# A change to a kernel

A Trainium2 kernel in raw Bass. Each change is traced through the code before it is run; then its result is given, and at the end why.

## The inputs

From the reference program:

~~~python
D_MODEL = 1024
BATCH = 1
SEQ = 512
DEPTH = 2
N_A = DEPTH // 2
N_B = DEPTH - N_A
N_HEADS = 16
HEAD_DIM = D_MODEL // N_HEADS
CONV_W = 31
FFN_DIM = 2816
FFN_CONV_W = 3
PLE_DIM = 256
Q_BLOCK = 128
LN_EPS = 1e-5
DN_ALPHA = (2.0 * DEPTH) ** 0.25
DN_BETA = (8.0 * DEPTH) ** -0.25
DEPTH_2 = 1
HEAD_DIM_2 = 64
ROPE_DIM = HEAD_DIM_2 // 4
ROPE_THETA = 500000.0
DIFF_HEADS = 4
DIFF_V_DIM = 2 * HEAD_DIM_2
NSA_HEADS = 8
NSA_KV_HEADS = 2
NSA_GROUP = NSA_HEADS // NSA_KV_HEADS
N_BRANCH = 3
CMP_BLOCK = 32
CMP_STRIDE = 16
CMP_HIDDEN = 4 * HEAD_DIM_2
SEL_BLOCK = 64
SEL_TOP_N = 16
WINDOW = 512
D_FF = 2816
SEL_Q_CHUNK = 64
MIX_WIDTH = DIFF_HEADS * DIFF_V_DIM + NSA_HEADS * HEAD_DIM_2
IN_SIZES = (DIFF_HEADS * 2 * HEAD_DIM_2, DIFF_HEADS * 2 * HEAD_DIM_2, DIFF_HEADS * DIFF_V_DIM,
            NSA_HEADS * HEAD_DIM_2) + (NSA_KV_HEADS * HEAD_DIM_2,) * 6 + (NSA_HEADS * N_BRANCH,)
IN_WIDTH = sum(IN_SIZES)
EPS = 1e-6
NEG_INF = -1e30
FORCE_SCORE = 1e9
def setup_inputs(seed=0):
    out = dict(first_inputs(seed))
    for name, value in second_inputs(seed + 1).items():
        if name != "x":
            out[name + "_2"] = value
    return out
def setup_inputs(seed=0):
    import zlib
    import numpy as np
    out = dict(_drawn_inputs(seed))
    spreads = {}
    factors = {'a_pw1_b': 4.302,
     'a_ln_g': 4.801,
     'a_ln_b': 4.452,
     'ffn_conv_b': 6.452,
     'lambda_k2_2': 40.875,
     'cmp_pe_k_2': 25.554,
     'a_pw2_b': 3.458}
    for name, (base, spread) in spreads.items():
        noise = np.random.default_rng([zlib.crc32(name.encode()), seed]).standard_normal(out[name].shape)
        drawn = base * np.exp(spread * noise) if base else spread * noise
        out[name] = jnp.asarray(drawn.astype(out[name].dtype))
    for name, factor in factors.items():
        out[name] = (out[name] * factor).astype(out[name].dtype)
    return out
~~~

## The kernel

This version passes the check below. Parts that the changes do not touch are left out, as marked.

~~~python
from contextlib import ExitStack
import concourse.bass as bass
from concourse import mybir
F32 = mybir.dt.float32
F32R = mybir.dt.float32r
BF16 = mybir.dt.bfloat16
ACT = mybir.ActivationFunctionType
ALU = mybir.AluOpType
AX_X = mybir.AxisListType.X
P = 128
S = 512
D = 1024
KT = D // P
# ... lines 14 to 21 stand in the diff
LN_EPS = 1e-5
RMS_EPS = 1e-6
ALPHA = 4.0 ** 0.25
NEG = -1e30
SLOTS = 4
LEAD = SLOTS - 1
CMP_BLOCK = 32
CMP_STRIDE = 16
NC = S // CMP_STRIDE - 1
# ... lines 31 to 44 left out
NCHUNKS = 0
for _n, _k in COUNTS:
    CHUNK[_n] = NCHUNKS
    NCHUNKS += _k
PARAMS = [("pw1_ba", KT), ("pw1_bg", KT), ("dw_w", KT * CONV_W), ("dw_b", KT), ("aln_g", KT), ("aln_b", KT),
# ... lines 50 to 104 left out
def build_block(nc, ws, xT, pT, params, consts, rope, w1, out):
    with ExitStack() as ctx:
        def sb(name, shape, dt=F32):
            return ctx.enter_context(nc.sbuf_tensor(name, shape, dt))
        def sem(name):
            return ctx.enter_context(nc.semaphore(name))
        def overlay(specs):
            with ExitStack() as sub:
                return [sub.enter_context(nc.sbuf_tensor(n, s, d)) for n, s, d in specs]
        raw, = overlay([("raw", [P, SLOTS, 1024], F32)])
        wL = sb("wL", [P, SLOTS, 1024], F32R)
        wH = sb("wH", [P, SLOTS, 1024], F32R)
        xf = sb("xf", [P, KT, S])
        xH = sb("xH", [P, KT, S], F32R)
        x_squares, = overlay([("x_squares", [P, KT, S], F32)])
        xL = sb("xL", [P, KT, S], F32R)
        tmp = sb("tmp", [P, 10, S])
        rstd = sb("rstd", [P, S])
        par = sb("par", [P, NPAR])
        con = sb("con", [P, NCON])
        bcon = sb("bcon", [P, 3 * P], BF16)
        tri = sb("tri", [P, 2, P], F32R)
        vturn0 = sb("vturn0", [P, S])
        st = sb("st", [P, 160])
# ... lines 129 to 137 stand in the diff
            ("lg", [P, 2, SCORE_COLS], F32), ("spH", [P, 2, SCORE_COLS], F32R),
            ("spL", [P, 2, SCORE_COLS], F32R), ("aT", [P, 2, SCORE_COLS], F32)])
        _, pf, pH, pL = overlay([("pgap", [P, 18944], F32), ("pf", [P, 2, S], F32), ("pH", [P, 2, S], F32R),
                                 ("pL", [P, 2, S], F32R)])
        common = [("ropeT", [P, 2, S], F32), ("ksT", [P, S], F32), ("kwT", [P, S], F32), ("vsN", [P, QT, P], F32),
                  ("vwN", [P, QT, P], F32), ("gN", [P, QT, 24], F32), ("kcC", [P, 32], F32), ("vcC", [P, P], F32)]
        (ropeT, ksT, kwT, vsN, vwN, gN, kcC, vcC, w1b, kcvc, blk_v, hid, hidT) = overlay(common + [
            ("w1b", [P, 2, PAIRS * CMP_HID], F32), ("kcvc", [P, 2, S], F32), ("blk_v", [P, PAIRS, 2, NC], F32),
            ("hid", [P, 2 * CMP_HID], F32), ("hidT", [P, 4, 2 * NC], F32)])
        (dqT, dkT, dvN, AT, pcT, pc_n, oN, oT, nqT) = overlay(
            [(n + "_", s, d) for n, s, d in common] + [
                ("dqT", [P, 2, S], F32), ("dkT", [P, 2, S], F32), ("dvN", [P, 2, QT, P], F32),
                ("AT", [P, 2, SCORE_COLS], F32), ("pcT", [P, QT, P], F32), ("pc_n", [P, 2, QT, NC], F32),
                ("oN", [P, QT, DIFF_HEADS * P], F32), ("oT", [P, 4, S], F32), ("nqT", [P, 2, S], F32)])[8:]
        flat = tmp[:].rearrange("p a b -> p (a b)")
# ... lines 153 to 156 left out
        ps = [ctx.enter_context(nc.psum_tensor(f"ps{i}", [P, 512], F32)) for i in range(8)]
        def pc(name, n=0, w=1):
            return par[:, bass.ds(PCOL[name] + n, w)]
        def cc(name, w=P):
            return con[:, CCOL[name]:CCOL[name] + w]
        identB, maskSB, maskCB = bcon[:, 0:P], bcon[:, P:2 * P], bcon[:, 2 * P:3 * P]
        in_loaded = sem("in_loaded")
        x_loaded = [sem(f"x_loaded{k}") for k in range(KT)]
        raw_loaded = [sem(f"raw_loaded{j}") for j in range(SLOTS)]
        high_ready = sem("high_ready")
        low_ready = sem("low_ready")
        chunk_done = sem("chunk_done")
# ... lines 169 to 172 left out
        src_ready = sem("src_ready")
# ... lines 174 to 179 left out
        rstd_ready = sem("rstd_ready")
        normed = sem("normed")
        affine = sem("affine")
        glu_sig = sem("glu_sig")
        glu_pad = sem("glu_pad")
# ... lines 185 to 190 stand in the diff
        res_scaled = sem("res_scaled")
        p_loaded = sem("p_loaded")
        p_high = sem("p_high")
        p_ready = sem("p_ready")
        ple_sig = sem("ple_sig")
# ... lines 196 to 252 left out
        def fp(ap):
            return ap.bitcast(F32)
        @block.sync
        def _(sp_e):
# ... lines 257 to 263 left out
            for c in range(2, SLOTS):
                sp_e.dma_start(raw[:, c, :], ws[c]).then_inc(raw_loaded[c], 16)
            def load(t, j):
                c = t * SLOTS + j
                sp_e.wait_ge(chunk_done, c - SLOTS + 1)
                sp_e.dma_start(raw[:, j, :], ws[bass.ds(c, 1)].rearrange("o p n -> (o p) n"))\
                    .then_inc(raw_loaded[j], 16)
            with sp_e.Fori(1, NCHUNKS // SLOTS) as t:
                for j in range(SLOTS):
                    load(t, j)
            for j in range(NCHUNKS % SLOTS):
                load(NCHUNKS // SLOTS, j)
            for n in range(KT):
                sp_e.wait_ge(updated, 16 + n + 1)
                sp_e.dma_start(out[n * P:n * P + P, :], xf[:, n, :]).then_inc(out_done, 16)
            sp_e.wait_ge(out_done, 16 * KT)
        @block.gpsimd
        def _(pool):
# ... lines 282 to 291 stand in the diff
                split(NCHUNKS // SLOTS, j)
        NORM = {n: i for i, n in enumerate(["conf", "mix0", "ffn0", "mix1", "ffn1", "ff1_pre", "ff1_post",
                                            "mix_pre", "mix_post", "ff2_pre", "ff2_post"])}
        def squares_of(name):
            return mixer_squares if name == "mix_post" else x_squares
        DIVIDING = {n: len([m for m in list(NORM)[:i] if not m.endswith("pre")]) for n, i in NORM.items()}
# ... lines 298 to 306 left out
        def _(pe):
            def three(bank, w, rh, rl, start, stop, c=None):
                slot, cols = w
                pe.matmul(bank, wH[:, slot, cols], rh, start=start, stop=False)
                pe.matmul(bank, wH[:, slot, cols], rl, start=False, stop=False)
                return pe.matmul(bank, wL[:, slot, cols], rh, start=False, stop=stop)
            def tile_product(bank, c, slot, rH=xH, rL=xL):
                pe.wait_ge(low_ready, c + 1)
                for k in range(KT):
                    mm = three(bank, (slot, slice(k * P, k * P + P)), rH[:, k, :], rL[:, k, :],
                               k == 0, k == KT - 1)
                mm.then_inc(chunk_done, 1)
            def first_pair(b0, b1, c, xname, norm=None):
                pe.wait_ge(low_ready, c + 2)
                for k in range(KT):
                    pe.wait_ge(x_ready, 8 * XV[xname] + k + 1)
                    cols = slice(k * P, k * P + P)
                    for i, b in enumerate((b0, b1)):
                        mm = three(b, ((c + i) % SLOTS, cols), xH[:, k, :], xL[:, k, :], k == 0, k == KT - 1)
                        if k == KT - 1:
                            mm.then_inc(chunk_done, 1)
                    if norm:
                        one_square(norm, k, 5)
            def full_product(name, nk, rH, rL, ready, ready_base, banks_free):
                c0 = CHUNK[name]
                def one_k(k, j, first=False, last=False):
# ... lines 333 to 343 left out
                    mm.then_inc(chunk_done, 1)
                before = 1 + (nk - 2) % SLOTS
                steps = (nk - 1 - before) // SLOTS
# ... lines 347 to 353 left out
            def mean_product(name, src):
                i = SRC[name]
                if src is xf:
# ... lines 357 to 359 left out
                    for n in range(2 * PAIRED, KT):
                        pe.wait_ge(src_ready, 8 * i + n + 1)
# ... lines 362 to 364 left out
                for n in range(KT):
                    pe.wait_ge(src_ready, 8 * i + n + 1)
# ... lines 367 to 371 left out
            def one_square(name, n, bank):
                pe.wait_ge(squared, 8 * NORM[name] + n + 1)
                pe.matmul(ps[bank][:], cc("mean"), sq[n % 2], start=n == 0, stop=n == KT - 1).then_inc(sumsq, 1)
            def post_sumsq(name):
                squares = squares_of(name)
                pe.wait_ge(src_ready, 8 * SRC[name] + 2)
# ... lines 378 to 390 left out
            def ffn(inst, xname, ple_tiles=0):
# ... lines 392 to 403 left out
                with pe.Fori(1, FT // 2) as t:
# ... lines 405 to 410 left out
            def ple(layer, xname):
# ... lines 412 to 415 left out
                for i, (kind, n) in enumerate(PLE_ORDER[2:]):
                    c = c0 + 2 + i
                    if kind == "gate":
                        if n >= 4:
                            pe.wait_ge(ple_sig, KT * layer + n - 3)
                        tile_product(ps[n % 4][:], c, c % SLOTS)
                        continue
                    pe.wait_ge(low_ready, c + 1)
                    if n:
                        pe.wait_ge(ple_mul, KT * layer + 4)
                    for m in range(4):
                        for k in range(2):
# ... lines 428 to 455 stand in the diff
            mean_product("mix0", xf)
            sumsq_product("mix0", 1)
            ple(0, "mix0")
            ffn(0, "mix0", KT)
            mean_product("ffn0", xf)
            sumsq_product("ffn0", 1)
            c0 = CHUNK["qkv"]
            def project(p, j, which):
                if which != 1 and p:
                    pe.wait_ge(q_free, p * 4 + (which + 1))
                elif p > 1:
                    pe.wait_ge(m_ready, p - 1)
                bank = 5 if p == 0 else 7 - which % 2
                tile_product(ps[bank][:], p * 3 + (c0 + which), (c0 + 3 * p + which) % SLOTS)
            def turn_values(p, j):
                pe.wait_ge(qkv_copied, p * 4 + 3)
                for kt in range(QT):
                    mm = pe.transpose(ps[7][:, kt * P:kt * P + P], vT[:, kt * P:kt * P + P], cc("ident"))
                mm.then_inc(vt_ready, 1)
            def scores(p, j, h):
                pe.wait_ge(qkv_copied, p * 4 + 2)
                r = slice(DH * h, DH * h + DH)
                for kt in range(QT):
                    b = ps[3 * h + TILE_BANK[kt]]
                    o = TILE_COL[kt]
                    pe.matmul(b[:, o:o + TILE_W[kt]], kT[r, j, kt * P:kt * P + P], qT[r, j, kt * P:S],
# ... lines 482 to 565 left out
            for i in range(2):
                pe.wait_ge(b7_read, USE["item", i] + 1)
                pe.matmul(ps[3 + i][:], cc("swap"), kcvc[:, i, :], start=True, stop=True).then_inc(swapped, 1)
# ... lines 569 to 732 left out
        def _(act):
            def load_p(layer):
                act.dma_start(pf[:], pT[layer].rearrange("(k p) t -> p k t", p=P)).then_inc(p_loaded, 16)
            def high(c, t=0):
                act.wait_ge(raw_loaded[c % SLOTS], t * 16 + 16 * (c // SLOTS + 1))
                act.activation(wH[:, c % SLOTS, :], raw[:, c % SLOTS, :], ACT.Copy).then_inc(high_ready, 1)
            def high_after(c, t=0):
                act.wait_ge(chunk_done, t * SLOTS + (c + 1))
                high(c + LEAD, t)
# ... lines 742 to 752 left out
            for n in range(KT):
                act.wait_ge(x_loaded[n], 16)
                act.activation(xH[:, n, :], xf[:, n, :], ACT.Copy).then_inc(x_high, 1)
# ... lines 756 to 759 left out
            act.activation(identB, cc("ident"), ACT.Copy).then_inc(const_ready, 1)
            act.activation(tri[:, 0, :], cc("negtri"), ACT.Copy).then_inc(const_ready, 1)
            act.activation(tri[:, 1, :], cc("negone"), ACT.Copy).then_inc(const_ready, 1)
            act.activation(maskSB, cc("maskS"), ACT.Copy).then_inc(const_ready, 1)
            act.activation(maskCB, cc("maskC"), ACT.Copy).then_inc(const_ready, 1)
            for n, f in (("ff1_post", 0.5), ("ff2_post", 0.5), ("subln", 1.0 - LAMBDA_INIT)):
                w = dict(PARAMS)[n]
                act.activation(pc(n, 0, w), pc(n, 0, w), ACT.Copy, scale=f).then_inc(const_ready, 1)
            def one_square(name, n, src):
# ... lines 769 to 771 left out
                act.activation(sq[n % 2], src[:, n, :], ACT.Square).then_inc(squared, 1)
# ... lines 773 to 776 left out
            def square_and_high(name, n):
                one_square(name, n, xf)
                act.activation(xH[:, n, :], xf[:, n, :], ACT.Copy, scale=pc(name, n)).then_inc(x_high, 1)
            def inverse_std(name, bank, eps):
# ... lines 781 to 784 left out
                act.activation(rstd[:], ps[bank][:], ACT.Ln, bias=cc("eps", 2)[:, eps:eps + 1]).then_inc(log_ready, 1)
                act.wait_ge(log_ready, i + 1)
                act.activation(rstd[:], rstd[:], ACT.Exp, scale=-0.5).then_inc(rstd_ready, 1)
            def layer_norm(name, src, g, b, before=None):
# ... lines 789 to 795 left out
                for n in range(KT + 2):
# ... lines 797 to 807 left out
                    if name != "conf":
                        if n < KT:
                            act.wait_ge(normed, 8 * DIVIDING[name] + n + 1)
                            act.activation(xH[:, n, :], src[:, n, :], ACT.Identity, bias=pc(b, n)).then_inc(x_high, 1)
# ... lines 812 to 818 left out
                    if n < KT:
# ... lines 820 to 823 left out
                        act.activation(cH[:, n, :], src[:, n, :], ACT.Copy).then_inc(affine, 1)
            def ple(layer):
                c0 = CHUNK[f"ple{layer}"]
                act.preload_act_table(ACT.Sigmoid)
                for i, (kind, n) in enumerate(PLE_ORDER):
                    act.wait_ge(chunk_done, c0 + i + 1)
                    if kind == "gate":
                        if n >= 4:
                            act.wait_ge(ple_free, KT * layer + n - 3)
                        act.activation(tmp[:, n % 4, :], ps[n % 4][:], ACT.Sigmoid).then_inc(ple_sig, 1)
                    high_after(c0 + i)
            def p_parts(layer):
                act.wait_ge(p_loaded, 16 * layer + 16)
                for k in range(2):
                    act.activation(pH[:, k, :], pf[:, k, :], ACT.Copy).then_inc(p_high, 1)
            def ffn(inst):
                c0 = CHUNK[f"gateup{inst}"]
                act.preload_act_table(ACT.Silu)
                with act.Fori(0, FT // 2) as t:
                    for j in range(2):
                        f = t * 2 + j
                        high_after(c0 + 2 * j, t)
                        if inst < 2:
                            act.wait_ge(h_made, t * 2 + (24 * inst + j + 1))
                            act.activation(tmp[:, j, :], ps[2 * j][:], ACT.Identity,
                                           scale=pc(f"fcw{inst}", f * FCONV_W + 2), bias=pc(f"fcb{inst}", f))\
                                .then_inc(tap2, 1)
                            act.wait_ge(tap10, t * 4 + (2 * FT * inst + 2 * j + 2))
                            act.activation(tmp[:, j, :], tmp[:, j, :], ACT.Silu).then_inc(gate_act, 1)
                        else:
                            act.wait_ge(gate_scaled, t * 2 + (FT * (inst - 2) + j + 1))
                            act.activation(tmp[:, j, :], tmp[:, j, :], ACT.Silu).then_inc(gate_act, 1)
                        high_after(c0 + 2 * j + 1, t)
                        act.wait_ge(h_made, t * 2 + (24 * inst + 2 + j + 1))
                        act.activation(hH[:, bass.ds(f, 1), :].rearrange("p o t -> p (o t)"), tmp[:, 2 + j, :],
# ... lines 859 to 874 stand in the diff
            layer_norm("mix0", xf, "mix_g0", "mix_b0", "pw2")
            ple(0)
            ffn(0)
            layer_norm("ffn0", xf, "ffn_g0", "ffn_b0", "down0")
            def copy_qkv(p, j, which):
                act.wait_ge(chunk_done, CHUNK["qkv"] + 3 * p + which + 1)
                if which == 0:
                    act.activation(qT[:, j, :], ps[7][:], ACT.Copy, scale=DH ** -0.5).then_inc(qkv_copied, 1)
                elif which == 1:
                    act.activation(kT[:, j, :], ps[6][:], ACT.Copy).then_inc(qkv_copied, 1)
                else:
                    act.activation(vT[:], ps[7 if p else 5][:], ACT.Copy).then_inc(qkv_copied, 1)
                high_after(CHUNK["qkv"] + 3 * p + which)
                act.wait_ge(qkv_copied, p * 4 + (which + 1))
                act.sem_inc(q_free, 1)
            def copy_values(p, j):
                act.wait_ge(vt_ready, p + 1)
                act.activation(vN[:, j, :, :].rearrange("p a b -> p (a b)"), ps[7][:], ACT.Copy).then_inc(qkv_copied, 1)
                act.wait_ge(qkv_copied, p * 4 + 4)
                act.sem_inc(q_free, 1)
            def softplus_log(p, h, first):
                act.wait_ge(z_ready, p * 2 + (h + 1))
                if not first:
# ... lines 898 to 901 left out
                act.activation(lg[:, h, :], lg[:, h, :], ACT.Exp, scale=-1.0).then_inc(e_ready, 1)
            def softplus_end(p, h):
                act.wait_ge(e_ready, p * 2 + (h + 1))
                act.activation(lg[:, h, :], lg[:, h, :], ACT.Ln, bias=1.0).then_inc(ln_ready, 1)
            def softplus_high(p, h):
                act.wait_ge(sp_ready, p * 6 + (3 * h + 3))
                act.activation(spH[:, h, :], lg[:, h, :], ACT.Copy).then_inc(sp_high, 1)
# ... lines 909 to 934 left out
            act.sem_inc(q_free, 1)
# ... lines 936 to 954 left out
            def post_norm(name):
                for n in range(KT):
                    act.wait_ge(src_ready, 8 * SRC[name] + n + 1)
                    act.activation(squares_of(name)[:, n, :], tmp[:, n, :], ACT.Square).then_inc(squared, 1)
# ... lines 959 to 961 left out
            act.wait_ge(chunk_done, CHUNK["down2"] + FT)
# ... lines 963 to 968 left out
            def take_second(i):
                kind, name, h = ITEMS[i]
                if kind in ("turn", "gate"):
# ... lines 972 to 975 left out
                    else:
                        dst = {"vs": vsN[:], "vw": vwN[:], "dv": dvN[:, h % 2, :, :]}[name]
# ... lines 978 to 990 left out
            act.activation(hidT[:].rearrange("p k c -> p (k c)"), ps[3][:, 0:8 * NC], ACT.Copy).then_inc(hid_ready, 1)
            item(8)
            act.wait_ge(hid_psum, 3)
            act.activation(vcC[0:NC, :], ps[5][0:NC, 0:P], ACT.Copy).then_inc(hid_ready, 1)
            act.activation(kcC[:, 0:NC], ps[4][:, 0:NC], ACT.Copy).then_inc(hid_ready, 1)
            item(9)
            def exps(u, m):
                act.wait_ge(max_ready, 8 * u + 4 * m + 4)
                for t in range(QT):
                    qt = QT - 1 - t
                    o, f = TILE_COL[t], TILE_OFF[t]
                    act.activation(prob[:, m, f:f + TILE_W[t]], ps[3 * m + TILE_BANK[t]][:, o:o + TILE_W[t]], ACT.Exp,
                                   bias=st[:, 4 * m + qt:4 * m + qt + 1],
                                   accum_out=st[:, 8 + 4 * m + qt:9 + 4 * m + qt]).then_inc(p_exp, 1)
            def copy_turned(m, n):
                act.wait_ge(turned, n)
                for b, off, w in BANKS3:
                    act.activation(AT[:, m, off:off + w], ps[3 * m + b][:, 0:w], ACT.Copy).then_inc(at_ready, 1)
            def copy_output(u):
# ... lines 1010 to 1013 left out
                else:
                    j, g = (u - DIFF_HEADS) // 2, (u - DIFF_HEADS) % 2
                    r = slice(DH * g, DH * g + DH)
                    act.activation(oT[r, j, :], ps[6][r, :], ACT.Copy).then_inc(o_copied, 1)
# ... lines 1018 to 1022 left out
            def head_inverse_std():
# ... lines 1024 to 1027 left out
                act.activation(st[:, 96:112], st[:, 48:64], ACT.Exp, scale=-0.5).then_inc(head_std, 1)
# ... lines 1029 to 1065 left out
            for n in range(DIFF_HEADS):
                act.wait_ge(o_turned, n + 1)
                act.activation(xH[:, n, :], ps[n][:], ACT.Copy, scale=pc("subln")).then_inc(x_high, 1)
            act.wait_ge(o_copied, NUNITS)
            for n in range(DIFF_HEADS, KT):
                act.activation(xH[:, n, :], oT[:, n - DIFF_HEADS, :], ACT.Copy).then_inc(x_high, 1)
# ... lines 1072 to 1077 left out
        def _(dve):
            def low_part(n):
                dve.tensor_tensor(xL[:, n, :], xf[:, n, :], fp(xH[:, n, :]), ALU.subtract).then_inc(x_ready, 1)
            dve.memset(gpad[:, :, 0:CONV_W - 1], 0.0).then_inc(glu_pad, 1)
            for c in range(2):
                dve.wait_ge(high_ready, c + 1)
                dve.tensor_tensor(wL[:, c, :], raw[:, c, :], fp(wH[:, c, :]), ALU.subtract).then_inc(low_ready, 1)
# ... lines 1085 to 1088 left out
            dve.sem_inc(glu_banks_free, 2)
            def take_banks(name, fn):
                for n in range(KT):
                    if n < 7:
                        dve.wait_ge(bank_done, 7 * FULL[name] + n + 1)
                    else:
                        dve.wait_ge(chunk_done, CHUNK[name] + dict(COUNTS)[name])
                    fn(n)
            def add_residual(name, n):
                dve.tensor_tensor(xf[:, n, :], ps[n][:], xf[:, n, :], ALU.add).then_inc(src_ready, 1)
                if n % 2 == 0 and n:
                    dve.wait_ge(src_ready, 8 * SRC[name] + n)
                    dve.tensor_tensor(tmp[:, n // 2 - 1, :], xf[:, n - 2, :], xf[:, n - 1, :], ALU.add)\
                        .then_inc(paired, 1)
            def normalise(name, dst, src, finish, lag, g=None):
                dve.wait_ge(rstd_ready, NORM[name] + 1)
                for n in range(KT + lag):
                    if n < KT and g:
                        dve.scalar_tensor_tensor(dst[:, n, :], src[:, n, :], pc(g, n), rstd[:], ALU.mult,
                                                 ALU.mult).then_inc(normed, 1)
                    elif n < KT:
                        dve.tensor_tensor(dst[:, n, :], src[:, n, :], rstd[:], ALU.mult).then_inc(normed, 1)
                    if n >= lag:
                        finish(n - lag)
            def pre_low(name, n):
                dve.wait_ge(x_high, 8 * XH[name] + n + 1)
                dve.scalar_tensor_tensor(xL[:, n, :], xf[:, n, :], pc(name, n), fp(xH[:, n, :]), ALU.mult,
                                         ALU.subtract).then_inc(x_ready, 1)
            def layer_norm(name, src, g=None, b=None):
# ... lines 1118 to 1121 left out
                for n in range(KT):
                    dve.tensor_tensor(src[:, n, :], src[:, n, :], ps[0][:], ALU.subtract).then_inc(centered, 1)
                def finish(n):
                    if name == "ffn1":
                        pre_low("ff1_pre", n)
                    elif name == "conf":
                        dve.wait_ge(affine, 2 * n + 2)
                        dve.tensor_tensor(cL[:, n, :], src[:, n, :], fp(cH[:, n, :]), ALU.subtract).then_inc(c_ready, 1)
                    else:
                        dve.wait_ge(x_high, 8 * XH[name] + n + 1)
                        dve.scalar_tensor_tensor(xL[:, n, :], src[:, n, :], pc(b, n), fp(xH[:, n, :]), ALU.add,
                                                 ALU.subtract).then_inc(x_ready, 1)
# ... lines 1134 to 1140 left out
            def ple_tiles(layer):
                for n in range(KT):
                    dve.wait_ge(ple_sig, KT * layer + n + 1)
                    dve.wait_ge(chunk_done, CHUNK[f"ple{layer}"] + PLE_ORDER.index(("proj", n // 4)) + 1)
                    g_n = tmp[:, n % 4, :]
                    dve.tensor_tensor(g_n, ps[4 + n % 4][:], g_n, ALU.mult).then_inc(ple_mul, 1)
# ... lines 1147 to 1149 left out
                    dve.scalar_tensor_tensor(xf[:, n, :], xf[:, n, :], ALPHA, g_n, ALU.mult, ALU.add)\
                        .then_inc(ple_free, 1)
                dve.wait_ge(ple_free, KT * layer + KT)
            def ffn(inst):
                c0 = CHUNK[f"gateup{inst}"]
                dve.sem_inc(h_made, 2)
                if inst >= 2:
                    dve.wait_ge(rstd_ready, NORM[("ff1_pre", "ff2_pre")[inst - 2]] + 1)
                with dve.Fori(0, FT // 2) as t:
                    for j in range(2):
                        f = t * 2 + j
                        if inst < 2:
                            dve.wait_ge(tap2, t * 2 + (FT * inst + j + 1))
                            for tap in (1, 0):
                                back = FCONV_W - 1 - tap
                                dve.scalar_tensor_tensor(tmp[:, j, back:S], ps[2 * j][:, 0:S - back],
                                                         pc(f"fcw{inst}", f * FCONV_W + tap), tmp[:, j, back:S],
                                                         ALU.mult, ALU.add).then_inc(tap10, 1)
                                if tap == 1:
                                    dve.wait_ge(tap10, t * 4 + (2 * FT * inst + 2 * j + 1))
                        else:
                            dve.wait_ge(chunk_done, t * 4 + (c0 + 2 * j + 1))
                            dve.wait_ge(h_made, t * 2 + (24 * inst + j + 1))
                            dve.tensor_tensor(tmp[:, j, :], ps[2 * j][:], rstd[:], ALU.mult).then_inc(gate_scaled, 1)
                        dve.wait_ge(gate_act, t * 2 + (FT * inst + j + 1))
                        dve.wait_ge(chunk_done, t * 4 + (c0 + 2 * j + 2))
                        dve.tensor_tensor(tmp[:, 2 + j, :], ps[2 * j + 1][:], tmp[:, j, :], ALU.mult).then_inc(h_made, 1)
                        dve.wait_ge(h_high, t * 2 + (FT * inst + j + 1))
                        dve.tensor_tensor(hL[:, bass.ds(f, 1), :].rearrange("p o t -> p (o t)"), tmp[:, 2 + j, :],
                                          fp(hH[:, bass.ds(f, 1), :].rearrange("p o t -> p (o t)")), ALU.subtract)\
# ... lines 1180 to 1216 stand in the diff
            dve.wait_ge(res_scaled, KT)
            take_banks("pw2", lambda n: add_residual("mix0", n))
            ple(0)
            layer_norm("mix0", xf)
            ple_tiles(0)
# ... lines 1222 to 1225 left out
            for n in range(KT):
                dve.tensor_scalar(xf[:, n, :], xf[:, n, :], ALPHA, None, ALU.mult).then_inc(res_scaled, 1)
            def softplus(p, h):
                dve.wait_ge(ln_ready, p * 2 + (h + 1))
                for b, off, w in BANKS3:
                    dve.scalar_tensor_tensor(lg[:, h, off:off + w], ps[3 * h + b][:, 0:w], 0.0, lg[:, h, off:off + w],
                                             ALU.max, ALU.add).then_inc(sp_ready, 1)
            def softplus_low(p, h):
                dve.wait_ge(sp_high, p * 2 + (h + 1))
                dve.tensor_tensor(spL[:, h, :], lg[:, h, :], fp(spH[:, h, :]), ALU.subtract).then_inc(sp_low, 1)
            def pair(p):
# ... lines 1237 to 1241 left out
                m = bass.ds(p, 1)
                dve.tensor_tensor(mL[:, m, :].rearrange("p o t -> p (o t)"), ps[6][:],
                                  fp(mH[:, m, :].rearrange("p o t -> p (o t)")), ALU.subtract).then_inc(m_ready, 1)
            with dve.Fori(0, KT) as p:
# ... lines 1246 to 1254 left out
            def add_squares(name, n):
                if n >= 3 and n % 2:
                    s = squares_of(name)
                    dve.wait_ge(squared, 8 * NORM[name] + n - 1)
                    dve.tensor_tensor(s[:, n - 3, :], s[:, n - 3, :], s[:, n - 2, :], ALU.add).then_inc(paired, 1)
            def copy_product(name, n):
                dve.tensor_copy(tmp[:, n, :], ps[n][:]).then_inc(src_ready, 1)
                add_squares(name, n)
            def scale_product(name, n):
                dve.tensor_tensor(tmp[:, n, :], ps[n][:], rstd[:], ALU.mult).then_inc(src_ready, 1)
                add_squares(name, n)
            def post_norm(name, following=None):
                dve.wait_ge(rstd_ready, NORM[name] + 1)
                for n in range(KT + 3):
                    if n < KT:
                        dve.tensor_tensor(tmp[:, n, :], tmp[:, n, :], rstd[:], ALU.mult).then_inc(normed, 1)
                    if 1 <= n <= KT:
                        dve.wait_ge(normed, 8 * DIVIDING[name] + n)
                        dve.scalar_tensor_tensor(xf[:, n - 1, :], tmp[:, n - 1, :], pc(name, n - 1), xf[:, n - 1, :],
                                                 ALU.mult, ALU.add).then_inc(updated, 1)
# ... lines 1275 to 1281 left out
            dve.tensor_tensor(st[:, 0:2 * DH].rearrange("p (a d) -> p a d", a=2), lam[:, :, 0, :], lam[:, :, 1, :],
                              ALU.mult).then_inc(lam_steps, 1)
# ... lines 1284 to 1287 left out
            def take_item(i):
                kind, name, h = ITEMS[i]
                dve.wait_ge(chunk_done, hybrid0 + i + 1)
                if kind == "copy":
                    dve.tensor_tensor(kcvc[:, i, :], ps[7 - i][:], rstd[:], ALU.mult).then_inc(b7_read, 1)
                elif kind == "rope":
# ... lines 1294 to 1296 left out
                    dve.scalar_tensor_tensor(pre[:, r % 2, :], ps[ITEM_BANK.get(i, 7)][:], DH ** -0.5 if name in ("dq", "nq") else 1.0,
                                             rstd[:], ALU.mult, ALU.mult).then_inc(b7_read, 1)
                else:
                    dve.tensor_tensor(vturn0[:], ps[7][:], rstd[:], ALU.mult).then_inc(b7_read, 1)
            def finish_item(i):
                kind, name, h = ITEMS[i]
                if kind == "copy":
                    dve.wait_ge(swapped, i + 1)
                    blk = (blk_k, blk_v)[i]
                    for odd in range(2):
                        r = slice(DH * odd, DH * odd + DH)
                        for g in range(2):
                            src = kcvc[r, i, :] if g == odd else ps[3 + i][r, :]
                            src = src.rearrange("p (c s two) -> p s c two", s=8, two=2)
                            for half in range(2):
                                pe_ = par[r, PCOL[("pe_k", "pe_v")[i]] + 8 * half:][:, 0:8]\
                                    .unsqueeze(2).broadcast_to([DH, 8, NC])
                                ins = dve.tensor_tensor(blk[r, 8 * half:8 * half + 8, g, :],
                                                        src[:, :, half:half + NC, odd], pe_, ALU.add)
                    ins.then_inc(blocks_ready, 1)
                elif kind == "rope":
                    r = ROPES.index(i)
                    dst = {"ks": ksT[:], "kw": kwT[:], "dq": dqT[:, h % 2, :], "dk": dkT[:, h % 2, :],
# ... lines 1320 to 1325 left out
                    dve.tensor_tensor(rot, ps[7][:], ropeT[:, 1, :], ALU.mult).then_inc(b7_read, 1)
# ... lines 1327 to 1330 left out
                    dve.tensor_tensor(dst, pre[:, r % 2, :], rot, ALU.add).then_inc(roped, 1)
# ... lines 1332 to 1343 left out
            dve.scalar_tensor_tensor(st[:, 132:133], st[:, 131:132], -LAMBDA_INIT, st[:, 130:131], ALU.add,
                                     ALU.subtract).then_inc(lam_steps, 1)
# ... lines 1346 to 1479 left out
def lay_out(inputs):
# ... lines 1481 to 1512 left out
    def taps(w):
        return w.reshape(w.shape[0], -1, P).transpose(2, 1, 0).reshape(P, -1)
    v = {"pw1_ba": col(a["a_pw1_b"][0][:D]), "pw1_bg": col(a["a_pw1_b"][0][D:]), "dw_w": taps(a["a_dw_w"][0]),
         "dw_b": col(a["a_dw_b"][0]), "aln_g": col(a["a_ln_g"][0]), "aln_b": col(a["a_ln_b"][0]),
         "pw2_b": col(a["a_pw2_b"][0])}
# ... lines 1518 to 1581 left out
~~~

## The check

Each version is built for the chip and then run in the instruction-level simulator with its race detector on. The run must end, and the outputs must be finite and agree with the reference within bounds. A version can fail by a data race, a semaphore race, a deadlock, NaN or inf, wrong values, a read of memory that it has not written, or a refusal by the build. The simulator fills memory that was never written with NaN and refuses most reads of bytes that still belong to an earlier tile. The race detector takes semaphore waits and drains, with what follows from them, as order. Queue order serves between TensorE's matmuls and transposes, except in the row-tile case below; on another engine it does not order a compute instruction's write after an earlier compute instruction's read, whatever the distance. It also counts as data races, when nothing orders them, two engines on one PSUM bank and 32-partition quadrant, reads included; two matmuls from different row tiles of one tiling mode into one bank and quadrant; and two Pool instructions in which different Q7 cores both read or both write the same 16 partitions, the cores being counted from each operand's start partition. A wait on an engine's compute instruction covers its earlier compute instructions. Most reads of SBUF or PSUM bytes last written under another tensor's name are refused, padding included.

## Change 1, to the kernel above

~~~diff
--- before.py
+++ after.py
@@ -14,8 +14,10 @@
 F = 2816
 FT = F // P
 CONV_W = 31
-PE_TAPS = 9
-DVE_STEPS = CONV_W - PE_TAPS + 1
+PE_TAPS = 8
+POOL_TAPS = 6
+DVE_TAPS = CONV_W - PE_TAPS - POOL_TAPS
+FINISH_AT = 10
 FCONV_W = 3
 QT = S // P
 DH = 64
@@ -129,9 +131,13 @@
         sq = [tmp[:, 8, :], tmp[:, 9, :]]
         mixer_squares, = overlay([("mixer_squares", [P, KT, S], F32)])
         hH, hL = overlay([("hH", [P, FT, S], F32R), ("hL", [P, FT, S], F32R)])
-        cH, cL, gpad, diag = overlay([("cH", [P, KT, S], F32R), ("cL", [P, KT, S], F32R),
-                                      ("gpad", [P, 2, CONV_W - 1 + S], F32),
-                                      ("diag", [P, 2, PE_TAPS, P], F32)])
+        GP = CONV_W - 1 + S
+        cH, cL = overlay([("cH", [P, KT, S], F32R), ("cL", [P, KT, S], F32R)])
+        gpad, gH, gL, diagH, diagL, prods, pool_sum, dwH, dwL = overlay([
+            ("gpad", [P, 2, GP], F32), ("gH", [P, 2, GP], F32R),
+            ("gL", [P, 2, GP], F32R), ("diagH", [P, 2, PE_TAPS, P], F32R), ("diagL", [P, 2, PE_TAPS, P], F32R),
+            ("prods", [P, POOL_TAPS, S], F32), ("pool_sum", [P, 2, S], F32), ("dwH", [P, KT * CONV_W], F32R),
+            ("dwL", [P, KT * CONV_W], F32)])
         (mH, mL, qT, kT, vT, vN, lg, spH, spL, aT) = overlay([
             ("mH", [P, KT, S], F32R), ("mL", [P, KT, S], F32R), ("qT", [P, 2, S], F32), ("kT", [P, 2, S], F32),
             ("vT", [P, S], F32), ("vN", [P, 2, QT, P], F32),
@@ -185,6 +191,12 @@
         glu_banks_free = sem("glu_banks_free")
         taps = sem("taps")
         diag_ready = sem("diag_ready")
+        dw_high = sem("dw_high")
+        dw_low = sem("dw_low")
+        g_high = sem("g_high")
+        g_ready = sem("g_ready")
+        prod_ready = sem("prod_ready")
+        pool_added = sem("pool_added")
         conv_done = sem("conv_done")
         conv_free = sem("conv_free")
         c_ready = sem("c_ready")
@@ -282,10 +294,30 @@
             def split(t, j):
                 pool.wait_ge(high_ready, t * SLOTS + (j + 1))
                 pool.tensor_tensor(wL[:, j, :], raw[:, j, :], fp(wH[:, j, :]), ALU.subtract).then_inc(low_ready, 1)
+            def conv_part(n):
+                j = n % 2
+                pool.wait_ge(g_high, n + 1)
+                pool.tensor_tensor(gL[:, j, :], gpad[:, j, :], fp(gH[:, j, :]), ALU.subtract).then_inc(g_ready, 1)
+                pool.wait_ge(conv_free, n + 1)
+                for i in range(1, POOL_TAPS):
+                    pool.wait_ge(prod_ready, POOL_TAPS * n + i + 1)
+                    if i == 1:
+                        first = prods[:, 0, :]
+                    else:
+                        pool.wait_ge(pool_added, (POOL_TAPS - 1) * n + i - 1)
+                        first = pool_sum[:, j, :]
+                    pool.tensor_tensor(pool_sum[:, j, :], first, prods[:, i, :], ALU.add).then_inc(pool_added, 1)
             pool.wait_ge(low_ready, 2)
-            for j in range(2, SLOTS):
-                split(0, j)
-            with pool.Fori(1, NCHUNKS // SLOTS) as t:
+            split(0, 2)
+            pool.wait_ge(dw_high, 1)
+            pool.tensor_tensor(dwL[:], pc("dw_w", 0, KT * CONV_W), fp(dwH[:]), ALU.subtract).then_inc(dw_low, 1)
+            for n in range(KT):
+                for c in (2 * n + 3, 2 * n + 4):
+                    split(c // SLOTS, c % SLOTS)
+                conv_part(n)
+            c = 2 * KT + 3
+            split(c // SLOTS, c % SLOTS)
+            with pool.Fori(2 * KT // SLOTS + 1, NCHUNKS // SLOTS) as t:
                 for j in range(SLOTS):
                     split(t, j)
             for j in range(NCHUNKS % SLOTS):
@@ -428,28 +460,28 @@
                             cols = slice((2 * m + k) * P, (2 * m + k) * P + P)
                             mm = three(ps[4 + m][:], (c % SLOTS, cols), pH[:, k, :], pL[:, k, :], k == 0, k == 1)
                     mm.then_inc(chunk_done, 1)
-            def glu_products(n, j):
+            def glu_products(n):
                 pe.wait_ge(glu_banks_free, n + 1)
-                tile_product(ps[2 * j][:], n * 2, 2 * j)
-                tile_product(ps[2 * j + 1][:], n * 2 + 1, 2 * j + 1)
-            def conv_taps(n, j):
-                pe.wait_ge(glu_banks_free, n + 3)
-                pe.wait_ge(diag_ready, n * PE_TAPS + PE_TAPS)
+                for i in range(2):
+                    c = 2 * n + i
+                    tile_product(ps[c % SLOTS][:], c, c % SLOTS)
+            def conv_taps(n):
+                j = n % 2
+                pe.wait_ge(diag_ready, 2 * PE_TAPS * (n + 1))
+                pe.wait_ge(g_ready, n + 1)
                 pe.wait_ge(conv_free, n + 1)
+                bank = ps[4 + j][:]
                 for tap in range(PE_TAPS):
-                    mm = pe.matmul(ps[4 + j][:], diag[:, j, tap, :], gpad[:, j, tap:tap + S], start=tap == 0,
-                                   stop=tap == PE_TAPS - 1)
+                    high, low = gH[:, j, tap:tap + S], gL[:, j, tap:tap + S]
+                    pe.matmul(bank, diagH[:, j, tap, :], high, start=tap == 0, stop=False)
+                    pe.matmul(bank, diagH[:, j, tap, :], low, start=False, stop=False)
+                    mm = pe.matmul(bank, diagL[:, j, tap, :], high, start=False, stop=tap == PE_TAPS - 1)
                 mm.then_inc(conv_done, 1)
-            pe.sem_inc(conv_done, 2)
             first_pair(ps[0][:], ps[1][:], 0, "in")
-            with pe.Fori(0, KT // 2 - 1) as t:
-                glu_products(t * 2 + 1, 1)
-                conv_taps(t * 2, 0)
-                glu_products(t * 2 + 2, 0)
-                conv_taps(t * 2 + 1, 1)
-            glu_products(KT - 1, 1)
-            conv_taps(KT - 2, 0)
-            conv_taps(KT - 1, 1)
+            for n in range(1, KT):
+                glu_products(n)
+                conv_taps(n - 1)
+            conv_taps(KT - 1)
             mean_product("conf", tmp)
             sumsq_product("conf", 1)
             full_product("pw2", KT, cH, cL, c_ready, 0, lambda n: None)
@@ -859,16 +891,29 @@
                                        ACT.Copy).then_inc(h_high, 1)
                 highs(f"down{inst}")
             act.preload_act_table(ACT.Sigmoid)
-            with act.Fori(0, KT // 2) as t:
-                for j in range(2):
-                    act.wait_ge(conv_done, t * 2 + (j + 1))
-                    for tap in range(PE_TAPS):
-                        act.activation(diag[:, j, tap, :], cc("ident"), ACT.Copy,
-                                       scale=pc("dw_w", t * (2 * CONV_W) + (CONV_W * j + tap))).then_inc(diag_ready, 1)
-                    high_after(2 * j, t)
-                    act.wait_ge(glu_banks_free, t * 2 + (j + 1))
-                    act.activation(sq[j], ps[2 * j][:], ACT.Sigmoid, bias=pc("pw1_bg", t * 2 + j)).then_inc(glu_sig, 1)
-                    high_after(2 * j + 1, t)
+            act.activation(dwH[:], pc("dw_w", 0, KT * CONV_W), ACT.Copy).then_inc(dw_high, 1)
+            act.wait_ge(dw_low, 1)
+            for n in range(KT):
+                j = n % 2
+                if n >= 2:
+                    act.wait_ge(conv_done, n - 1)
+                for tap in range(PE_TAPS):
+                    for diag, weight in ((diagH, dwH), (diagL, dwL)):
+                        w = n * CONV_W + tap
+                        act.activation(diag[:, j, tap, :], cc("ident"), ACT.Copy, scale=fp(weight[:, w:w + 1]))\
+                            .then_inc(diag_ready, 1)
+                high_after(2 * n)
+                act.wait_ge(glu_banks_free, n + 1)
+                act.activation(sq[j], ps[2 * j][:], ACT.Sigmoid, bias=pc("pw1_bg", n)).then_inc(glu_sig, 1)
+                high_after(2 * n + 1)
+                act.wait_ge(glu_banks_free, n + 3)
+                act.activation(gH[:, j, :], gpad[:, j, :], ACT.Copy).then_inc(g_high, 1)
+                if n:
+                    act.wait_ge(pool_added, (POOL_TAPS - 1) * n)
+                for i in range(POOL_TAPS):
+                    tap = PE_TAPS + i
+                    act.activation(prods[:, i, :], gpad[:, j, tap:tap + S], ACT.Copy, scale=pc("dw_w", n * CONV_W + tap))\
+                        .then_inc(prod_ready, 1)
             act.preload_act_table_set("natural_log_exp_and_others")
             layer_norm("conf", tmp, "aln_g", "aln_b")
             highs("pw2")
@@ -1180,37 +1225,46 @@
                             .then_inc(h_ready, 1)
             dve.wait_ge(glu_pad, 1)
             dve.sem_inc(conv_free, 2)
-            with dve.Fori(0, KT // 2) as t:
-                for j in range(2):
-                    n = t * 2 + j
-                    conv = tmp[:, bass.ds(n, 1), :].rearrange("p o t -> p (o t)")
-                    dve.wait_ge(glu_sig, t * 2 + (j + 1))
-                    dve.wait_ge(chunk_done, t * 4 + (2 * j + 2))
-                    dve.scalar_tensor_tensor(gpad[:, j, CONV_W - 1:], ps[2 * j + 1][:], pc("pw1_ba", n), sq[j],
-                                             ALU.add, ALU.mult).then_inc(glu_banks_free, 1)
-                    dve.wait_ge(glu_banks_free, t * 2 + (j + 3))
-                    for tap in range(PE_TAPS, CONV_W):
-                        i = tap - PE_TAPS
-                        w = pc("dw_w", n * CONV_W + tap)
-                        dst = (conv, rstd[:])[i % 2]
-                        if i >= 2:
-                            dve.wait_ge(taps, t * (2 * DVE_STEPS) + (DVE_STEPS * j + i - 1))
-                        elif i == 1:
-                            dve.wait_ge(taps, t * (2 * DVE_STEPS) + (DVE_STEPS * j + 1))
-                        if i == 0:
-                            ins = dve.tensor_scalar(dst, gpad[:, j, tap:tap + S], w, pc("dw_b", n), ALU.mult, ALU.add)
-                        elif i == 1:
-                            ins = dve.tensor_scalar(dst, gpad[:, j, tap:tap + S], w, None, ALU.mult)
-                        else:
-                            ins = dve.scalar_tensor_tensor(dst, gpad[:, j, tap:tap + S], w, dst, ALU.mult, ALU.add)
-                        ins.then_inc(taps, 1)
-                    dve.wait_ge(taps, t * (2 * DVE_STEPS) + (DVE_STEPS * j + DVE_STEPS - 1))
-                    dve.tensor_tensor(conv, conv, rstd[:], ALU.add).then_inc(taps, 1)
-                    dve.wait_ge(taps, t * (2 * DVE_STEPS) + (DVE_STEPS * j + DVE_STEPS))
-                    dve.wait_ge(conv_done, n + 3)
-                    dve.tensor_tensor(conv, conv, ps[4 + j][:], ALU.add).then_inc(conv_free, 1)
-                    dve.wait_ge(conv_free, n + 3)
-                    dve.sem_inc(src_ready, 1)
+            sums = (ps[6][:], ps[7][:])
+            steps = DVE_TAPS + 2
+            def finish_conv(n):
+                dve.wait_ge(conv_done, n + 1)
+                dve.wait_ge(taps, steps * (n + 1))
+                dve.tensor_tensor(tmp[:, n, :], tmp[:, n, :], ps[4 + n % 2][:], ALU.add).then_inc(conv_free, 1)
+                dve.wait_ge(conv_free, n + 3)
+                dve.sem_inc(src_ready, 1)
+            for n in range(KT):
+                j = n % 2
+                dve.wait_ge(glu_sig, n + 1)
+                dve.wait_ge(chunk_done, 2 * n + 2)
+                if n >= 2:
+                    dve.wait_ge(pool_added, (POOL_TAPS - 1) * (n - 1))
+                dve.scalar_tensor_tensor(gpad[:, j, CONV_W - 1:], ps[2 * j + 1][:], pc("pw1_ba", n), sq[j],
+                                         ALU.add, ALU.mult).then_inc(glu_banks_free, 1)
+                dve.wait_ge(glu_banks_free, n + 3)
+                for i in range(DVE_TAPS):
+                    tap = PE_TAPS + POOL_TAPS + i
+                    w, g = pc("dw_w", n * CONV_W + tap), gpad[:, j, tap:tap + S]
+                    if i >= 2:
+                        dve.wait_ge(taps, steps * n + i - 1)
+                    elif n:
+                        dve.wait_ge(taps, steps * n)
+                    if i == 0:
+                        ins = dve.tensor_scalar(sums[0], g, w, pc("dw_b", n), ALU.mult, ALU.add)
+                    elif i == 1:
+                        ins = dve.tensor_scalar(sums[1], g, w, None, ALU.mult)
+                    else:
+                        dst = tmp[:, n, :] if i == DVE_TAPS - 1 else sums[i % 2]
+                        ins = dve.scalar_tensor_tensor(dst, g, w, sums[i % 2], ALU.mult, ALU.add)
+                    ins.then_inc(taps, 1)
+                    if i == FINISH_AT and n:
+                        finish_conv(n - 1)
+                dve.wait_ge(taps, steps * n + DVE_TAPS)
+                dve.tensor_tensor(tmp[:, n, :], tmp[:, n, :], sums[DVE_TAPS % 2], ALU.add).then_inc(taps, 1)
+                dve.wait_ge(taps, steps * n + DVE_TAPS + 1)
+                dve.wait_ge(pool_added, (POOL_TAPS - 1) * (n + 1))
+                dve.tensor_tensor(tmp[:, n, :], tmp[:, n, :], pool_sum[:, j, :], ALU.add).then_inc(taps, 1)
+            finish_conv(KT - 1)
             layer_norm("conf", tmp)
             for n in range(KT):
                 dve.tensor_scalar(xf[:, n, :], xf[:, n, :], ALPHA, pc("pw2_b", n), ALU.mult, ALU.add).then_inc(res_scaled, 1)
~~~

### Trace

1. Hunks in order.
- Constants: 8 taps for PE, 6 for Pool, `DVE_TAPS` = 31-8-6 = 17, `FINISH_AT` = 10.
- Overlays: `cH, cL` become their own overlay; a second one holds `gpad, gH, gL, diagH, diagL, prods, pool_sum, dwH, dwL`.
- Six new semaphores.
- Pool: splits interleaved with `conv_part`, plus the `dwL` subtraction.
- PE: unrolled loop, three F32R matmuls per tap into banks 4 and 5; `pe.sem_inc(conv_done, 2)` goes.
- ACT: `dwH`, both diagonals, `gH`, `prods`.
- DVE: partial sums in banks 6 and 7, delayed `finish_conv`; `rstd` leaves the convolution.

2. Overlay bytes. `overlay` closes its inner stack on return, so both lists start at one base. `cH` takes 0..16383 and `cL` 16384..32767. The second list has 3×4336 = 13008 (`gpad`, `gH`, `gL`), then 2×8192 for the diagonals, 12288 `prods`, 4096 `pool_sum`, 2×992: 47760 in all. `pf` sits above `pgap`, at 75776, so it is not touched; `hH, hL` already need 90112, so space does not grow.

3. Does writing `cH` or `cL` race with the convolution? ACT writes `cH` in `layer_norm("conf")`, whose statistics need all `src_ready` increments. The last comes after `finish_conv(7)`, which waits `conv_done` 8 (PE reads of gH, gL, diagonals) and `taps` 152 (DVE reads). Before that DVE waited `pool_added` 40, which covers Pool's subtraction and, through `prod_ready` 48, ACT's reads. The `normed`/`affine` chain brings this to both writers. `cH[:, n, :]` and `cL[:, n, :]` are written whole before `pw2` reads them, so no byte is read under an old name.

4. Weights. ACT writes `dwH`; Pool waits `dw_high` 1 and writes `dwL`; ACT waits `dw_low` 1 before reading either, which also proves its own write finished. ACT has already read `cc("ident")` and `pc(...)` just above, so par is loaded for ACT, and Pool inherits that through `dw_high`. The load wait itself is left out. Scales go through `fp(...)`, so they are F32 [P,1] operands. Pool's operands are all SBUF.

5. Diagonals and gH. At n=0 and 1 no wait is needed, since slots are fresh. At n=2 ACT waits `conv_done` 1: PE finished n=0 and slot 0 of `diagH`, `diagL`, `gH` is free. At n=7 it waits 6, meaning n=5. PE waited `g_ready`, so Pool's read of the old `gH` is covered as well. Each n makes 16 diagonals; PE waits `2 * PE_TAPS * (n + 1)`: 16, 64 at n=3, 128 at n=7. That matches.

6. Is padding read before being written? DVE's memset of columns 0..29 is followed by `dve.wait_ge(glu_pad, 1)` before any `gpad` body write. ACT's copy waits `glu_banks_free` n+3: 2 initial plus n+1, so the body and its earlier memset are complete. `gH` and `gL` are then written over all 542 columns, and the greatest PE slice is 7..518.

7. `gpad` slot reuse on DVE at n=2: it waits `pool_added` 5, so Pool finished n=0, and `prod_ready` 6 before it means ACT finished both `gH` and `prods` of n=0. DVE's own reads of n=0 were awaited by `taps` 19 at n=1's first tap. At n=7, `pool_added` 30 covers n=5. PE no longer reads `gpad`, so the removed order is not needed.

8. Pool sums. At n, i=1 waits `prod_ready` 6n+2 and adds prods 0 and 1; i=2 waits 6n+3 and `pool_added` 5n+1; i=5 waits 6n+6 and 5n+4. Five increments per n agree with every wait. ACT rewrites `prods` only after `pool_added` 5n. `pool_sum[j]` is rewritten after `conv_free` n+1, which from n=2 means finish(n-2); finish waited `taps` 19(n-1), including DVE's read of that slot. Closed by `pool.wait_ge(conv_free, n + 1)`.

9. DVE tap chain. i=0 and 1 write banks 6 and 7, after `taps` 19n from n=1 on. i=2 waits 19n+1, i=15 waits 19n+14, so each accumulator's previous writer is complete. i=16 reads `sums[0]` into `tmp[:, n, :]`. Then 19n+17, adding `sums[1]` (17%2=1), whose last write was i=15; then 19n+18, adding `pool_sum`, giving 19n+19 = `steps * (n + 1)`. Taps 14..30, 8..13 and 0..7 cover 31 once each, and the bias enters at i=0.

10. Operand rules. Each DVE instruction has at most one PSUM tensor input, and PSUM writes are F32. Banks 6 and 7 have no other user here: products use 0..3, convolution 4 and 5. PE next reaches 7 in `keep_warm` at the end of `sumsq_product("conf", 1)`, behind the conf squares, and 6 in `pw2`, behind the conf statistics.

11. Banks 0..5. ACT reads `ps[2*j]` after `high_after(2*n)` has waited `chunk_done` 2n+1; DVE reads `ps[2*j+1]` after 2n+2. PE's n product waits `glu_banks_free` n+1, hence the n-2 reads. Conv bank 4+j is rewritten after `conv_free` n+1, and DVE reads it after `conv_done` n+1, counted correctly without the initial 2. `mean_product` comes after `conv_taps(7)`, whose `g_ready` 8 shows the last GLU reads finished.

12. Deadlock? Pool: split 2, weights, splits 3 and 4, part 0. ACT n=0 issues highs 3 and 4 after chunks 0 and 1, which `first_pair` supplies. PE n=1 needs `low_ready` 4 (splits 2 and 3), then `conv_taps(0)` needs `g_ready` 1 after split 4. Nothing waits backward. DVE n=1 at i=10 needs `conv_done` 1, given before PE's next product. Middle, n=4: Pool splits 11 and 12 need chunks 8 and 9, PE's product 4, which needs `low_ready` 10, given by trip 3. Part 4 needs `conv_free` 5, from finish(2) inside DVE n=3. Last: splits 17 and 18, part 7, then split 19, which waits for high 19 during `pw2`; PE starts `pw2` on split 16, made before part 6. The Fori resumes at 5×4 = 20.

13. Semaphore races? `taps`, `conv_free`, `pool_added`, `prod_ready`, `diag_ready`, `g_high`, `conv_done` have one incrementing engine each. `low_ready` changes owner after Pool's wait for 2.

14. Precision. diagH·gH + diagH·gL + diagL·gH drops only low·low, as `three` does. F32R inputs are written as F32R. Odd tap offsets are element aligned; the Trainium skill states no stricter rule for an F32R moving operand.

15. Weighing: no fault was found. The riskiest access is the `gpad` overwrite with four engines nearby, closed by `dve.wait_ge(pool_added, (POOL_TAPS - 1) * (n - 1))`; next is the `cH`/`gpad` overlap, closed by `finish_conv` and the statistics chain. The remaining doubt lies in left-out lines and builder limits. The version is expected to pass.

Verdict before the run: it passes the check (chance of passing: 83 in 100).

### Result

The version passed the check. It also gave the right result on a Trainium2 chip.

## Why change 1 passed

A near version failed with a data race:

~~~text
RaceCondition: Single-core race (core 0)
WRITE(dwH) without proper synchronization with prior op WRITE(pf) that updates p_loaded to 16, but this WRITE only waited on p_loaded >= 0. The prior op is SDMA packets on HWDGE queue of Activation (qActDynamicHW) engines 0,1,2,3,4,5,6,7,8,9,10,11,12,13,14,15 (#0 on engine 0).
Prior Instruction I-7086 : ACT DMACopy wait:S[in_loaded]>=32 out=[dt.float32@pf_set:[[1024, 128], [512, 2], [1, 512]]] in=[dt.float32@pT_set:[[512, 128], [65536, 2], [1, 512]]] queue=qActDynamicHW mode=Copy oob_is_err=True cce_op=AluOpType.bypass single_packet=False ant_dge_precooked=True  update:S[p_loaded]+=16
[cut]
~~~

From that version to this one:

~~~diff
--- before.py
+++ after.py
@@ -133,6 +133,7 @@
         hH, hL = overlay([("hH", [P, FT, S], F32R), ("hL", [P, FT, S], F32R)])
         GP = CONV_W - 1 + S
-        cH, cL, gpad, gH, gL, diagH, diagL, prods, pool_sum, dwH, dwL = overlay([
-            ("cH", [P, KT, S], F32R), ("cL", [P, KT, S], F32R), ("gpad", [P, 2, GP], F32), ("gH", [P, 2, GP], F32R),
+        cH, cL = overlay([("cH", [P, KT, S], F32R), ("cL", [P, KT, S], F32R)])
+        gpad, gH, gL, diagH, diagL, prods, pool_sum, dwH, dwL = overlay([
+            ("gpad", [P, 2, GP], F32), ("gH", [P, 2, GP], F32R),
             ("gL", [P, 2, GP], F32R), ("diagH", [P, 2, PE_TAPS, P], F32R), ("diagL", [P, 2, PE_TAPS, P], F32R),
             ("prods", [P, POOL_TAPS, S], F32), ("pool_sum", [P, 2, S], F32), ("dwH", [P, KT * CONV_W], F32R),
~~~

The place where this could most easily break is the layout of the convolution scratch. `overlay` closes its inner stack on return, so the lists printed from `mixer_squares` on start at the same base, and a longer list can reach buffers that are already in use.

`pf` lies behind `pgap`, 18944 × 4 = 75776 bytes up, and takes bytes 75776 to 79871. ACT fills it early with a DMA that increments `p_loaded`.

In the near version one list held `cH` and `cL` (32768 bytes) ahead of the rest. `dwH` then began at about 78,600 and ended at about 79,600, inside `pf`. The message names that pair: `WRITE(dwH)` against `WRITE(pf)`, with only `p_loaded >= 0` waited.

Here `cH, cL` have their own `overlay`, so the second list ends at about 47,800 and `dwH` takes about 45,800 to 46,800. The new sharing of `cH, cL` with the scratch is ordered by `finish_conv`, whose `dve.wait_ge(conv_done, n + 1)` and `taps` wait come before the last `src_ready`.

The deciding rule comes from the message: an engine write to bytes of an unfinished DMA must be ordered after that DMA's completion, as by a wait on its semaphore. The Trainium skill agrees, since data counts as landed only at the full completion count. The run shows a pass in the simulator and a right result on the chip.

The trace in hindsight. Step 2 decided it: it summed the second list to 47760 bytes and set that against `pf` at 75776, the overlap that the near version had. Step 3 closed the price of the shorter layout, the reuse of the scratch bytes by `cH` and `cL`.



Step 3's path through `mean_product` and `layer_norm`, step 4's first load wait, and steps 10 and 11 on the statistics before `pw2` rest partly on left-out lines. The pass settles these doubts for the check, and the build settles step 14's doubt about odd F32R offsets. Step 15 ranked the `gpad` overwrite as riskiest, while the near run shows that the layout was the place that broke.

To carry over. When a change adds buffers to an overlay that starts at a shared base, add up the bytes to each new buffer's end and compare them with every overlaid buffer that a DMA may still be filling. If the list is split to shorten it, check the order of the newly shared bytes too.
